# A change to a kernel

A Trainium2 kernel in raw Bass. Each change is traced through the code before it is run; then its result is given, and at the end why.

## The inputs

From the reference program:

~~~python
D_MODEL = 1024
BATCH = 1
SEQ = 512
DEPTH = 2
DEC_BATCH = 1
DEC_SEQ = 1024
PAST_LEN = 128
EPS = 1e-6
N_EVEN = (DEPTH + 1) // 2
N_ODD = DEPTH // 2
W_A = D_MODEL
S5_GROUP = 16
S5_GROUPS = W_A // S5_GROUP
S5_STATE = 64
MLA_HEADS = D_MODEL // 128
MLA_NOPE = 128
MLA_ROPE = 64
MLA_V = 128
W_B = MLA_HEADS * MLA_V
Q_LORA = (3 * D_MODEL) // 8
KV_LORA = D_MODEL // 4
ROPE_THETA = 10000.0
Q_BLOCK = 128
MLA_SCALE = (MLA_NOPE + MLA_ROPE) ** -0.5
W_C = D_MODEL
MLSTM_HEADS = 4
MLSTM_DH = W_C // MLSTM_HEADS
CONV_WIDTH = 3
CONV_PAD = CONV_WIDTH // 2
W_D = D_MODEL
GLA_HEADS = 4
GLA_DK_TOTAL = W_D // 2
GLA_DK = GLA_DK_TOTAL // GLA_HEADS
GLA_DV = W_D // GLA_HEADS
GATE_RANK = 16
GATE_TAU = 16.0
CHUNK = 64
EVEN_SPLITS = (W_A, W_A, Q_LORA, KV_LORA, MLA_ROPE, W_B)
IN_EVEN = sum(EVEN_SPLITS)
ODD_SPLITS = (W_C, W_C, W_C, W_C, 4 * MLSTM_HEADS, GLA_DK_TOTAL, GLA_DK_TOTAL, W_D, W_D, 2 * GATE_RANK)
IN_ODD = sum(ODD_SPLITS)
F32 = jnp.float32
~~~

## The kernel

This version passes the check below. Parts that the changes do not touch are left out, as marked.

~~~python
from contextlib import ExitStack
import math
import numpy as np
import concourse.bass as bass
from concourse import mybir
F32 = mybir.dt.float32
F32R = mybir.dt.float32r
ALU = mybir.AluOpType
ACT = mybir.ActivationFunctionType
AX_X = mybir.AxisListType.X
AX_XY = mybir.AxisListType.XY
P = 128
# ... lines 13 to 16 left out
NT = T // P
# ... lines 18 to 27 left out
CH = 8
# ... lines 29 to 38 left out
class Stage:
# ... lines 40 to 63 left out
    def ps(self, name, shape):
        return self.ctx.enter_context(self.nc.psum_tensor(f"{self.tag}_{name}", shape, F32))
# ... lines 66 to 124 left out
def even_front(nc, d, after):
    NPAIR = G5 // 2
    Q = 2 * NPAIR
    TC = CH * GC
    NC = NCS + NCP
    NB = NPAIR // 2
# ... lines 131 to 135 left out
    LEAD = 21
# ... lines 137 to 144 left out
    NG = len(order)
    last_group = {k: n + 1 for n, (k, c) in enumerate(order)}
    outs = []
    for n in range(NG):
        outs.append(("g", n))
        past = n + 1 - LEAD
        if past > 0 and past % PER == 1 and 1 <= past // PER <= NB:
            outs += [("y", 2 * (past // PER - 1) + j) for j in range(2)]
    place = {x: n for n, x in enumerate(outs)}
    def landed(x):
        n = place[x]
        return n % 4, 16 * (n // 4 + 1)
    with Stage(nc, "ef") as s:
# ... lines 158 to 162 left out
        stage = [s.sb(f"stage{k}", [P, 512]) for k in range(4)]
# ... lines 164 to 171 left out
        pwc = [s.sb(f"pwc{x}", [P, NB, CH + 1, 4]) for x in "ri"]
        pwb = [s.sb(f"pwb{x}", [P, NB, CH, 4]) for x in "ri"]
# ... lines 174 to 177 left out
        ut = [s.sb(f"ut{u}", [P, 4, NC]) for u in range(2)]
        wt = s.sb("wt", [P, 4, TC])
# ... lines 180 to 195 left out
        xt = [area[:, u * D:(u + 1) * D] for u in range(4)]
        hf = [area[:, (4 + u) * D:(5 + u) * D] for u in range(2)]
        sq = area[:, 6 * D:7 * D]
        pbase = 36 * NC + 1024
        small = area[:, pbase:pbase + 15 * Q].rearrange("p (k q) -> p k q", k=15)
# ... lines 201 to 212 stand in the diff
        sq_done, ms_done, rt_done, rs_done, xn_done, tp_done, hf_done, hi_done, lo_done = (
            s.sem(x) for x in ("sq_done", "ms_done", "rt_done", "rs_done", "xn_done", "tp_done", "hf_done", "hi_done", "lo_done"))
        w_in = s.sem("w_in")
        whi_done, wlo_done, grp_done, evac_done = (s.sem(x) for x in ("whi_done", "wlo_done", "grp_done", "evac_done"))
        out_done = [s.sem(f"out_done{k}") for k in range(4)]
        chain, sin_in, sin_out, tab_done, z_set = (s.sem(x) for x in ("chain", "sin_in", "sin_out", "tab_done", "z_set"))
        raw_in = [s.sem(f"raw_in{u}") for u in range(2)]
        ut_in = [s.sem(f"ut_in{u}") for u in range(2)]
        wt_in = s.sem("wt_in")
        bbd_done, bp_mul, bp_done, cp_mul, cp_done, tn_mul, tn_add, tn_done, tc_done = (
            s.sem(x) for x in ("bbd_done", "bp_mul", "bp_done", "cp_mul", "cp_done", "tn_mul", "tn_add", "tn_done", "tc_done"))
# ... lines 224 to 229 stand in the diff
            @block.sync
            def _(sp):
                def x_load(i):
                    if i >= 4:
                        sp.wait_ge(tp_done, i - 3)
# ... lines 235 to 252 left out
                def u_load(b):
# ... lines 254 to 259 left out
                    sp.dma_start(ut[b % 2][:, :, :].rearrange("p g n -> p (g n)"),
                                 d["uc"][k * P:(k + 1) * P, (b % 2) * 4 * NC:(b % 2 + 1) * 4 * NC]).then_inc(ut_in[b % 2], 16)
                def lag_store(b):
                    sp.wait_ge(row_copy, 2 * (b + 1))
                    sp.wait_ge(row_done, b + 1)
                    sp.dma_start(d["lagrow"][4 * b:4 * b + 4].rearrange("q c n -> (q c) n"),
                                 rows[:, :, :].rearrange("p l c -> p (l c)")).then_inc(lag_out, 16)
                def lag_load(b):
# ... lines 268 to 270 left out
                    for t in range(CH):
                        at = (CH - 1 - t) * GC
                        sp.dma_start(wt[t * GC:(t + 1) * GC, :, :],
                                     d["lagrow"][4 * b:4 * b + 4, :, at:at + TC].rearrange("g c n -> c g n")).then_inc(wt_in, 16)
# ... lines 275 to 292 left out
                for n in range(NG):
# ... lines 294 to 296 left out
                    if n >= LEAD and (n - LEAD) % PER == 0 and (n - LEAD) // PER <= NB:
                        b = (n - LEAD) // PER
                        if b == 0:
                            u_load(0)
                        if b + 2 < NB:
                            raw_load(b + 2)
                        if b + 1 < NB:
                            u_load(b + 1)
                    if n > LEAD and (n - LEAD) % PER == 1 and (n - LEAD) // PER < NB:
                        lag_store((n - LEAD) // PER)
                        lag_load((n - LEAD) // PER)
# ... lines 308 to 310 left out
                sp.wait_ge(y_mm, 2 * NB)
# ... lines 312 to 320 left out
            def _(pool):
# ... lines 322 to 351 left out
                for n in range(6, NG):
# ... lines 353 to 356 left out
                    if n == LEAD - 3:
                        pool.wait_ge(tab_done, 1)
                        decay(0)
                    if b >= 1 and (n - LEAD) % PER == 1 and b < NB:
# ... lines 361 to 366 left out
            def _(act):
# ... lines 368 to 383 left out
                def h_hi(i):
                    act.wait_ge(hf_done, 2 * (i + 1))
                    act.activation(hhi[:, :, i * P:(i + 1) * P], hf[i % 2].rearrange("p (k t) -> p k t", k=KT), ACT.Copy).then_inc(hi_done, 1)
                def store(x):
                    n = place[x]
                    src = stage[n % 4]
                    act.wait_ge(evac_done, n + 1)
# ... lines 391 to 402 left out
                    to, first = {"za": (d["za"], 8), "zb": (d["zb"], 16), "c": (d["q2"], 24), "kr": (d["q2"], 24)}[kind]
                    act.dma_start(to[(k - first) * P:(k - first + 1) * P, c * 512:(c + 1) * 512], src[:, :]).then_inc(out_done[n % 4], 16)
                def block_diag(b):
                    act.wait_ge(bp_done, 2 * (b + 1))
                    if b >= 2:
                        act.wait_ge(lag_mm, b - 1)
                    for h in range(2):
                        r = slice(64 * h, 64 * h + 64)
                        for x, sign in enumerate((1.0, -1.0)):
                            one = bp[r, x, 0, 0, TC - GC:TC]
                            both = bass.AP(one.tensor, one.offset, [one.ap[0], (TC + GC, 2), (TC, 2), (1, GC)])
# ... lines 414 to 417 left out
                        act.activation(tn[:, :, dr, :, to:to + NCP], tn[:, :, dr, :, c0:c0 + NCP], ACT.Copy).then_inc(tc_done, 1)
                def evac(x):
                    n = place[x]
                    if n >= 4:
# ... lines 422 to 432 stand in the diff
                    act.wait_ge(lag_mm, b + 1)
                    if b:
                        act.wait_ge(lag_out, 16 * b)
                    for to, dr, at in ((slice(0, 8), 1, slice(0, TC)), (slice(8, 15), 0, slice(GC, TC))):
                        act.activation(rows[:, to, :].rearrange("p l c -> p (l c)"), pk[64 * dr:64 * dr + 64, at], ACT.Copy).then_inc(row_copy, 1)
# ... lines 438 to 455 left out
                done = 2
                def catch_up(n, done):
                    while done < n:
                        evac(("g", done))
                        for k in [k for k in last_group if last_group[k] == done + 1 and k + 2 < NW]:
                            w_hi(k + 2)
                        done += 1
                    return done
                done = catch_up(4, done)
                act.wait_ge(s5_in, 112)
                act.activation(small[:, 3, :], small[:, 2, :], ACT.Exp).then_inc(sin_out, 1)
                done = catch_up(5, done)
                act.wait_ge(sin_in, 1)
                act.activation(small[:, 6, :], small[:, 4, :], ACT.Exp).then_inc(sin_out, 1)
                done = catch_up(6, done)
                act.wait_ge(sin_in, 2)
                act.activation(small[:, 9, :], small[:, 7, :], ACT.Sin).then_inc(sin_out, 1)
                act.activation(small[:, 10, :], small[:, 8, :], ACT.Sin).then_inc(sin_out, 1)
                done = catch_up(LEAD - 2, done)
# ... lines 475 to 481 stand in the diff
                        for j in range(2):
                            act.wait_ge(bt_mm, 2 * b + j + 1)
# ... lines 484 to 501 stand in the diff
                    act.wait_ge(after.first_in[k], 16)
                    act.activation(grouped(after.whi[:, k:k + 1, :]), by_group(after.wraw[:, k:k + 1, :]), ACT.Copy).then_inc(after.whi_done, 1)
                    act.wait_ge(after.raw_in[k % 4], 16 * (k // 4 + 1))
                    act.activation(after.ghi[:, k, :], after.raw[k % 4][:, :], ACT.Copy).then_inc(after.ghi_done, 1)
                done = catch_up(NG, done)
# ... lines 507 to 510 left out
            def _(dve):
# ... lines 512 to 525 left out
                def gains(i):
# ... lines 527 to 529 left out
                    for h in range(2):
                        dve.tensor_tensor(hf[i % 2][:, h * 512:(h + 1) * 512].rearrange("p (k t) -> p k t", k=4),
                                          tp[i % 2][:, h * 512:(h + 1) * 512].rearrange("p (k t) -> p k t", k=4),
                                          bc(gcol[:, 4 * h:4 * h + 4], 2, P), ALU.mult).then_inc(hf_done, 1)
# ... lines 534 to 619 left out
                def inputs(b):
# ... lines 621 to 630 left out
                    tmp = [tt_[x][:, 0:4 * TC] for x in range(2)]
# ... lines 632 to 653 left out
                def turns(b):
# ... lines 655 to 670 left out
                        for x, op in ((0, ALU.subtract), (1, ALU.add)):
                            dve.wait_ge(tn_mul, 8 * b + 4 * dr + 3 + x)
                            tt(out[x], out[x], tmp[x], op).then_inc(tn_add, 1)
                    for dr, c0 in ((0, NCP), (1, 0)):
                        dve.wait_ge(tn_add, 4 * b + 2 * dr + 2)
# ... lines 676 to 682 stand in the diff
                    dve.wait_ge(v_mm, p + 1)
                    if j == 0:
                        dve.wait_ge(tc_done, 2 * (b + 1))
                        dve.wait_ge(bp_done, 2 * (b + 2 if b + 1 < NB else NB))
                    else:
                        dve.wait_ge(cp_done, 2 * (b + 2 if b + 1 < NB else NB))
                    if p:
                        dve.wait_ge(rot_done, 2 * p)
                    for o, x, y in ((zz[:, 0, :, j, 1:NC], vr, c), (zz[:, 1, :, j, 1:NC], vi, c), (tmp[0], vi, sn), (tmp[1], vr, sn)):
                        tt(o, x, y, ALU.mult).then_inc(rot_mul, 1)
                    for x, op in ((0, ALU.add), (1, ALU.subtract)):
                        dve.wait_ge(rot_mul, 4 * p + 3 + x)
# ... lines 695 to 703 left out
                def lag_rows(b):
                    dve.wait_ge(row_copy, 2 * (b + 1))
                    if b:
                        dve.wait_ge(row_done, b)
                    dve.scalar_tensor_tensor(mid[:, :], ident4[:, :], dsk[:, 4 * b:4 * b + 1], pk[0:64, 0:GC],
                                             ALU.mult, ALU.add).then_inc(mid_done, 1)
                    dve.wait_ge(mid_done, b + 1)
                    tt(rows[:, 7, :], mid[:, :], rows[:, 7, :], ALU.add).then_inc(row_done, 1)
# ... lines 712 to 729 left out
                def weights(n):
                    k = (n + 2) // 3
                    if n % 3 == 1 and LATE <= k < NW:
                        w_lo(k)
                dve.wait_ge(z_set, 4)
# ... lines 735 to 747 stand in the diff
                    rotate(b, 1)
                    weights(first + 2)
                    scan(b)
# ... lines 751 to 757 stand in the diff
                    dve.wait_ge(after.ghi_done, k + 1)
                    tt(after.glo[:, k, :], after.raw[k % 4][:, :], after.ghi[:, k, :].bitcast(F32), ALU.subtract).then_inc(after.glo_done, 1)
            @block.tensor
            def _(pe):
                def flip(i):
                    pe.wait_ge(xn_done, i + 1)
                    if i >= 2:
                        pe.wait_ge(hf_done, 2 * (i - 1))
                    for k in range(KT):
                        mm = pe.transpose(tp[i % 2][:, k * P:(k + 1) * P], xt[i % 4][:, k * P:(k + 1) * P], ident[:, :])
                    mm.then_inc(tp_done, 1)
                def group(n):
# ... lines 770 to 779 stand in the diff
                        pe.matmul(out, ah, hlo[:, f, tc], start=False, stop=False)
                        mm = pe.matmul(out, al, hhi[:, f, tc], start=False, stop=(f == KT - 1))
                    mm.then_inc(grp_done, 1)
                def bt_flip(b):
                    for j in range(2):
                        pe.wait_ge(bp_done, 2 * (b + 1))
                        if b >= 2:
                            pe.wait_ge(evac_done, place[("y", 2 * (b - 2) + j)] + 1)
# ... lines 788 to 802 stand in the diff
                                at = 64 * dr + 32 * j
                                mm = pe.matmul(pk[at:at + 2 * GC, 0:TC], bbd[b % 2][:, x, dr, j, :],
                                               cp[b % 2][:, x, dr, j, dr * GC:dr * GC + TC], start=(x == 0), stop=(x == 1),
                                               skip_group_check=True)
                    mm.then_inc(lag_mm, 1)
                def chunk_in(b, j):
# ... lines 809 to 823 stand in the diff
                    pe.wait_ge(wt_in, 128 * (b + 1))
                    pe.wait_ge(hs_done, 2 * (b + 1))
                    pe.wait_ge(btr_done, 2 * min(b + 1, NB - 1) + 2)
# ... lines 827 to 835 stand in the diff
                                for g in range(2):
                                    r = slice(64 * g, 64 * g + 64)
                                    h = hs[r, x, dr, j, :] if dr == 0 else hs[r, x, dr, j, ::-1]
                                    end = x == 1 and dr == 1
                                    mm = pe.matmul(out[g], cp[b % 2][r, x, dr, j, at:at + TC], h, start=False, stop=end, skip_group_check=True)
# ... lines 841 to 848 left out
                group(1)
                flip(8)
                flip(9)
                group(2)
                flip(10)
# ... lines 854 to 860 stand in the diff
                        bt_flip(b)
                    group(n)
# ... lines 863 to 875 stand in the diff
                    group(n)
                pe.wait_ge(evac_done, place[("y", 2 * NB - 1)] + 1)
                for f in range(after.F0):
                    pe.wait_ge(after.w_ready, f + 1)
                    pe.wait_ge(after.glo_done, f + 1)
                    for h in range(2):
                        after.product(pe, f, h)
def glu(nc, d, start, after):
    NW, NG, KC = D // W256, 6, 5
# ... lines 885 to 888 left out
    with Stage(nc, "gl") as s:
# ... lines 890 to 900 left out
        s.sb("first", [P, 16 * D])
        ghi, glo = (g0hi, start.ghi, g2hi), (g0lo, start.glo, g2lo)
        raw, wraw, whi, wlo = start.raw, (start.wraw, w1raw), (start.whi, w1hi), (start.wlo, w1lo)
        ring = [s.ps(f"ring{k}", [P, 512]) for k in range(4)]
        acc = [s.ps(f"acc{u}", [P, 1024]) for u in range(2)]
# ... lines 906 to 917 left out
        def place(g):
# ... lines 919 to 924 left out
        with s.block() as block:
            @block.sync
            def _(sp):
# ... lines 928 to 934 left out
                def gated_in(g):
                    rows, cols = place(g)
# ... lines 937 to 952 left out
                for g in range(4, TG):
# ... lines 954 to 964 left out
                    if g == TG - 2:
                        sp.wait_ge(grp_done, 3 * NG)
                        sp.wait_ge(w_ready, made(2, 1))
                        for u, done in enumerate((after.first_in, after.second_in)):
                            sp.wait_ge(cf_out[u], 16)
                            sp.dma_start(after.cf[u][:, :, :], d["q2"][0:KC * P, cut(chunk[u])].rearrange("(k p) t -> p k t", p=P)).then_inc(done, 16)
# ... lines 971 to 995 left out
            def _(act):
# ... lines 997 to 1018 left out
                def gate(g):
# ... lines 1020 to 1022 left out
                    act.activation(sg[g % 2][:, :], start.bank[g] if g < 2 else ring[g % 4][:, :], ACT.Sigmoid).then_inc(sg_done, 1)
# ... lines 1024 to 1030 left out
                for g in range(TG):
                    if g >= 2:
                        gate(g)
                    if g:
                        rows, cols = place(g - 1)
# ... lines 1036 to 1043 left out
                rows, cols = place(TG - 1)
# ... lines 1045 to 1090 left out
            def _(pe):
# ... lines 1092 to 1106 left out
                for j in range(1, 3):
                    gh, gl = ghi[chunk[j]], glo[chunk[j]]
                    for f in range(KT):
                        pe.wait_ge(glo_done, j * KT + f + 1)
                        for h in range(2):
                            out, wc = ring[(2 * j + h) % 4][:, :], slice(h * P, (h + 1) * P)
# ... lines 1113 to 1117 left out
                for g in range(NG, TG):
# ... lines 1119 to 1125 left out
                    for f in range(KT):
                        pe.matmul(ring[g % 4][:, :], whi[u][:, f, wc], ghi[c][:, f, :], start=(f == 0), stop=False)
                        pe.matmul(ring[g % 4][:, :], whi[u][:, f, wc], glo[c][:, f, :], start=False, stop=False)
                        mm = pe.matmul(ring[g % 4][:, :], wlo[u][:, f, wc], ghi[c][:, f, :], start=False,
                                       stop=(f == KT - 1))
                    mm.then_inc(grp_done, 1)
def attention(nc, d, ahead, start):
# ... lines 1133 to 1142 left out
    def fillers(n):
# ... lines 1144 to 1147 left out
        elif r == 2:
            out = [("q", h, 0)]
        elif r == 3:
            out = [("k", h, 0)]
        elif r == 5 and h % 2 == 0:
            out = [("v", h // 2, b) for b in range(2)]
        elif r == 8 and h + 1 < HEADS:
            out = [("k", h + 1, 1), ("k", h + 1, 2)]
        elif r in (9, 10) and h + 1 < HEADS:
# ... lines 1157 to 1171 left out
    slot = {x: i for i, x in enumerate(ring_items)}
    made = {x: i + 1 for i, x in enumerate(proj)}
    roped = {x: i for i, x in enumerate([x for x in opening if x[0] == "r"])}
    with Stage(nc, "at") as s:
# ... lines 1176 to 1205 left out
        sc = [s.ps(f"sc{u}", [P, LS]) for u in range(2)]
        ring = [s.ps(f"ring{u}", [P, 512]) for u in range(3)]
        o = s.ps("o", [P, 512])
# ... lines 1209 to 1247 left out
        with s.block() as block:
            @block.sync
            def _(sp):
# ... lines 1251 to 1283 left out
                def place(m):
                    h, t, _ = tile_of(2 * m)
                    return slice(h * P, (h + 1) * P), slice(t * P, (t + 2) * P)
                def z_load(m):
                    rows, t = place(m)
# ... lines 1289 to 1291 left out
                def y_store(m):
                    rows, t = place(m)
# ... lines 1294 to 1406 left out
            def _(act):
# ... lines 1408 to 1430 left out
                def rope_swap(x):
# ... lines 1432 to 1435 left out
                    for a in range(2):
                        of, to = slice(64 * (1 - a), 64 * (2 - a)), slice(64 * a, 64 * (a + 1))
                        act.activation(r2[i % 2][to, :], ring[slot[x] % 3][of, :], ACT.Copy, scale=sign[of, :]).then_inc(swap_done, 1)
                def project_high(x):
                    act.wait_ge(pj_mm, made[x])
                    act.wait_ge(*reader(x))
                    act.activation(target(x, True), ring[slot[x] % 3][:, :], ACT.Copy).then_inc(ph_done, 1)
# ... lines 1443 to 1453 left out
                def turned_high(n, g):
# ... lines 1455 to 1458 left out
                    act.activation(pth[m % 2][:, 4 * g:4 * g + 4, n % 2, :],
                                   ring[slot["t", n, g] % 3][:, :].rearrange("p (c q) -> p c q", q=P), ACT.Copy).then_inc(hi_done, 1)
# ... lines 1461 to 1514 left out
            def _(dve):
# ... lines 1516 to 1524 left out
                def query_rope(x):
# ... lines 1526 to 1533 left out
                    tt(by_position(r1[u][:, :], c), by_position(ring[slot[x] % 3][:, :], c), table(0, c), ALU.mult).then_inc(rope_mul, 1)
# ... lines 1535 to 1537 left out
                def project_low(x):
                    dve.wait_ge(ph_done, made[x])
                    dve.wait_ge(*reader(x))
                    tt(target(x, False), ring[slot[x] % 3][:, :], target(x, True).bitcast(F32), ALU.subtract).then_inc(pl_done, 1)
# ... lines 1542 to 1555 left out
                def turned_low(n, g):
                    m = n // 2
                    dve.wait_ge(hi_done, before(n) + g + 1)
                    tt(ptl[m % 2][:, 4 * g:4 * g + 4, n % 2, :], ring[slot["t", n, g] % 3][:, :].rearrange("p (c q) -> p c q", q=P),
# ... lines 1560 to 1613 left out
            def _(pe):
                def free(x):
                    i = slot[x]
# ... lines 1617 to 1621 left out
                    elif was[0] == "r":
# ... lines 1623 to 1631 left out
                def project(x):
                    kind, h, c = x
                    free(x)
                    out = ring[slot[x] % 3]
# ... lines 1636 to 1651 left out
                def rope_group(x):
# ... lines 1653 to 1656 left out
                    sums(ring[slot[x] % 3][:, :],
                         [((rhi[p % 2][:, k, :], rlo[p % 2][:, k, :]), (chi[:, k, cut(c)], clo[:, k, cut(c)])) for k in range(3)]).then_inc(rope_mm, 1)
                def scores(n, c):
# ... lines 1660 to 1662 left out
                    if c == 0:
# ... lines 1664 to 1667 left out
                        elif r == 4:
                            pe.wait_ge(pl_done, made["q", h, 2])
                        elif r == 8:
# ... lines 1671 to 1675 left out
                    elif n == 1:
# ... lines 1677 to 1685 left out
                def turn(n, g):
# ... lines 1687 to 1691 left out
                    for c in range(4):
                        mm = pe.transpose(ring[slot["t", n, g] % 3][:, c * P:(c + 1) * P].bitcast(F32R), prr[n % 3][:, (4 * g + c) * P:(4 * g + c + 1) * P], identr[:, :])
                    mm.then_inc(tr_done, 1)
                def values(m, half):
                    h, t, (t0, ln) = tile_of(2 * m)
                    nb = ln // P
                    if half == 0:
# ... lines 1699 to 1701 left out
                        elif m % 6 == 4:
# ... lines 1703 to 1727 left out
class FirstPass:
    NT1 = 3
    KO = 2 * D // P
    def __init__(self, nc, outer, tag, w_out, yt, even):
# ... lines 1732 to 1736 left out
        with Stage(nc, tag) as s:
# ... lines 1738 to 1742 left out
            if not even:
# ... lines 1744 to 1748 left out
                third, self.tmp, first, second = (s.ps(x, [P, D]) for x in ("acc2", "tmp", "acc0", "acc1"))
                self.acc = [first, second, third]
# ... lines 1751 to 1790 left out
class OddStart:
    NT0 = 4
    def __init__(self, outer):
# ... lines 1794 to 1796 left out
        (self.sq_done, self.ms_done, self.rt_done, self.rs_done, self.xn_done, self.tp_done, self.hf_done, self.hi_done,
         self.lo_done) = (outer.sem(x) for x in ("sq_done", "ms_done", "rt_done", "rs_done", "xn_done", "tp_done", "hf_done",
# ... lines 1799 to 1842 left out
def out_projection(nc, d, tag, pre, post, segments, even, odd=None):
    KO, NT1, order = pre.KO, pre.NT1, pre.order
    LAST = 4
    segs, first = [], 0
    for x, out, t0, n in segments:
        segs += [(x, out, first + i) for i in range(n)]
        first += n
    total = first
# ... lines 1851 to 1853 left out
    with Stage(nc, tag) as s:
# ... lines 1855 to 1863 left out
        else:
            lastw = s.sb("lastw", [P, 4, D], F32R)
            s.sb("first", [P, 4 * D])
# ... lines 1867 to 1877 left out
        if even:
            pre.acc = [s.ps(f"acc{u}", [P, D]) for u in range(3)]
            pre.tmp = s.ps("tmp", [P, D])
# ... lines 1881 to 1888 left out
        if odd:
# ... lines 1890 to 1893 left out
            odd.first = acc[0][:, 0:512]
            odd.h0, odd.w01 = (hhi, hlo), (hwhi, hwlo)
            odd.stage, odd.stagew = ([w[:, k, 1, :] for k in range(4)] for w in (w1raw, w1words))
# ... lines 1897 to 1907 left out
        with s.block() as block:
            @block.sync
            def _(sp):
# ... lines 1911 to 1936 left out
                def h_load(i):
# ... lines 1938 to 1942 left out
                    elif i:
# ... lines 1944 to 1987 left out
            def _(act):
# ... lines 1989 to 1995 left out
                def h_hi(i):
                    act.wait_ge(odd.hf_done, 2 * (i + 1))
# ... lines 1998 to 2036 left out
            def _(dve):
# ... lines 2038 to 2045 left out
                def gains(i):
# ... lines 2047 to 2049 left out
                    for h in range(2):
                        dve.tensor_tensor(hx[i % 2][:, h * 512:(h + 1) * 512].rearrange("p (k t) -> p k t", k=4),
                                          acc[0][:, h * 512:(h + 1) * 512].rearrange("p (k t) -> p k t", k=4),
                                          bc(hgcol[:, 4 * h:4 * h + 4], 2, P), ALU.mult).then_inc(odd.hf_done, 1)
# ... lines 2054 to 2086 left out
            def _(pe):
                def flip(i):
# ... lines 2089 to 2092 left out
                    else:
                        pe.wait_ge(odd.hf_done, 2 * i)
# ... lines 2095 to 2097 left out
                def first_group():
                    pe.wait_ge(odd.wlo_done, 1)
                    pe.wait_ge(odd.lo_done, OddStart.NT0)
                    out = odd.first
# ... lines 2102 to 2141 left out
def odd_front(nc, d, start, cell):
# ... lines 2143 to 2153 left out
    NG = len(order)
# ... lines 2155 to 2168 left out
    place = {x: i for i, x in enumerate(outs)}
# ... lines 2170 to 2179 left out
    def slot(n):
        h, r = divmod(n - START, SPAN)
        return (h, r) if 0 <= h < GH else (None, None)
# ... lines 2183 to 2198 left out
    with Stage(nc, "of") as s:
# ... lines 2200 to 2234 left out
        stage, stagew, ahead = start.stage, start.stagew, start.raw23
# ... lines 2236 to 2253 left out
        ring = [s.ps(f"ring{k}", [P, 512]) for k in range(3)]
        pk = s.ps("pk", [P, 1024])
        po = s.ps("po", [P, 1024])
        pa = s.ps("pa", [P, 512])
        cs = cell.cs
        cell.bank = [pk[:, 512:1024], po[:, 512:1024], pa[:, :], po[:, 0:512], pk[:, 0:512]]
        tp = [pk, po]
        kb = [pk[:, 0:512], pk[:, 512:1024]]
# ... lines 2262 to 2264 left out
        xn_done, tp_done, hf_done, hi_done, lo_done = start.xn_done, start.tp_done, start.hf_done, start.hi_done, start.lo_done
        w_in, whi_done, wlo_done, grp_done = start.w_in, start.whi_done, start.wlo_done, start.grp_done
        t_mm, evac_done = s.sem("t_mm"), s.sem("evac_done")
# ... lines 2268 to 2285 left out
        with s.block() as block:
            @block.sync
            def _(sp):
# ... lines 2289 to 2393 left out
                for n in range(6, NG):
# ... lines 2395 to 2397 left out
                    h, r = slot(n)
# ... lines 2399 to 2425 left out
            def _(pool):
# ... lines 2427 to 2437 left out
                done = 4
                for n in range(NG):
                    while done < NW and done <= order[n][0] + 1:
                        w_lo(done)
                        done += 1
# ... lines 2443 to 2459 left out
            def _(act):
# ... lines 2461 to 2476 left out
                def h_hi(i):
                    act.wait_ge(hf_done, 2 * (i + 1))
                    act.activation(hhi[i // 4][:, :, i % 4 * P:(i % 4 + 1) * P], hf[i % 2].rearrange("p (k t) -> p k t", k=KT), ACT.Copy).then_inc(hi_done, 1)
                def store(i):
# ... lines 2481 to 2484 left out
                    src = stage[i % 4]
                    act.wait_ge(evac_done, i + 1)
# ... lines 2487 to 2494 left out
                def evac(x):
                    i = place[x]
# ... lines 2497 to 2508 left out
                    act.activation(stage[i % 4][:, :], ring[i % 3][:, :] if i else start.first, func, scale=GK ** -0.5 if name == "q" else 1.0).then_inc(evac_done, 1)
# ... lines 2510 to 2556 left out
                def value_out(h, m):
                    a, n, nx, first = steps[m]
# ... lines 2559 to 2564 left out
                def state_out(h, m):
                    a, n, nx, first = steps[m]
# ... lines 2567 to 2619 left out
                for n in range(len(OUT_AT) + 1, NG):
                    h, r = slot(n)
# ... lines 2622 to 2656 left out
            def _(dve):
# ... lines 2658 to 2666 left out
                def gains(i):
# ... lines 2668 to 2670 left out
                    for h in range(2):
                        tt(hf[i % 2][:, h * 512:(h + 1) * 512].rearrange("p (k t) -> p k t", k=4),
                           tp[i % 2][:, h * 512:(h + 1) * 512].rearrange("p (k t) -> p k t", k=4),
                           bc(gcol[:, 4 * h:4 * h + 4], 2, P), ALU.mult).then_inc(hf_done, 1)
                def negatives(h, i):
# ... lines 2676 to 2681 left out
                    elif i == 0 and h:
# ... lines 2683 to 2701 left out
                def advance(h, m):
                    a, n, nx, first = steps[m]
# ... lines 2704 to 2709 left out
                    if first:
# ... lines 2711 to 2815 left out
                for x_, tps in enumerate((pk, po)):
# ... lines 2817 to 2851 left out
            def _(pe):
                def flip(i):
                    pe.wait_ge(xn_done, i + 1)
                    if i >= NT0 + 2:
                        pe.wait_ge(hf_done, 2 * (i - 1))
# ... lines 2857 to 2859 left out
                def group(n, part=(0, KT)):
                    k, c = order[n]
                    i = place[("g", n)]
                    if part[0] == 0:
                        pe.wait_ge(wlo_done, k + 1)
                        pe.wait_ge(lo_done, 4 * (c + 1))
                        if i >= 3:
                            pe.wait_ge(evac_done, i - 2)
                    out = ring[i % 3][:, :]
# ... lines 2869 to 2879 left out
                def turn_group(n):
                    i, j = place[("t", n)], place[("g", n)]
                    if not any(turned(x) for x in range(n)):
                        pe.wait_ge(words_set, 1)
                    pe.wait_ge(evac_done, max(j + 1, i - 2))
                    for b in range(4):
                        mm = pe.transpose(ring[i % 3][:, b * P:(b + 1) * P].bitcast(F32R), stagew[j % 4][:, b * P:(b + 1) * P], identw[:, :])
                    mm.then_inc(t_mm, 1)
                def gates(h, i):
                    a, c = divmod(i, 3)
                    pe.wait_ge(w2_done, 2 * (h + 1))
                    if h == 0:
                        pe.wait_ge(lr_done, 1)
                        pe.wait_ge(hf_done, 2 * NT)
                    if i >= 2:
                        pe.wait_ge(x_done, 6 * h + i - 1)
                    elif h:
                        pe.wait_ge(tv_done, NS * h)
                    pe.matmul(kb[i % 2], w2[:, a, :], lr[:, c * 512:(c + 1) * 512], start=True, stop=True).then_inc(pre_mm, 1)
                def key_flip(h, m):
                    a, n, nx, first = steps[m]
# ... lines 2901 to 2908 left out
                def key_value(h, m):
                    a, n, nx, first = steps[m]
# ... lines 2911 to 2945 left out
                def gate_flip(x_):
# ... lines 2947 to 2952 left out
                    for n in range(NT):
                        mm = pe.transpose((pk, po)[x_][:, n * 64:(n + 1) * 64], (g_c, g_e)[x_][:, n * P:(n + 1) * P], ident[0:64, 0:64])
# ... lines 2955 to 2985 left out
                for n in range(6, NG):
# ... lines 2987 to 2990 left out
                    h, r = slot(n)
# ... lines 2992 to 3023 left out
def mlstm(nc, d, ahead, start):
    NC, CW_ = LS // W256, W256
# ... lines 3026 to 3047 left out
        for dr in states_of(j):
# ... lines 3049 to 3064 left out
    slot = {x: i for i, x in enumerate(ring_items)}
    OZ = 8
    with Stage(nc, "mh") as s:
# ... lines 3068 to 3082 left out
        s.sb("first", [P, 7 * D + 512])
# ... lines 3084 to 3092 left out
        ring = [s.ps(f"ring{u}", [P, 512]) for u in range(4)]
        pf = [s.ps(f"pf{u}", [P, 2, 512]) for u in range(2)]
# ... lines 3095 to 3108 left out
        o_mm, den_done, r_done, hf_done = (s.sem(x) for x in ("o_mm", "den_done", "r_done", "hf_done"))
# ... lines 3110 to 3113 left out
        def at_ring(*item):
            return ring[slot[item] % 4][:, :]
# ... lines 3116 to 3125 left out
        with s.block() as block:
# ... lines 3127 to 3270 left out
            def _(act):
# ... lines 3272 to 3330 left out
                def square(g):
                    n = number(*blocks[g % NH])
                    act.wait_ge(hf_done, 2 * (g + 1))
# ... lines 3334 to 3425 left out
            def _(dve):
# ... lines 3427 to 3470 left out
                def outputs(g):
# ... lines 3472 to 3483 left out
                    dve.tensor_scalar(hh[:, n, :], pf[u][:, 0, 0:MD], w[:, 4:5], None, ALU.mult).then_inc(hf_done, 1)
                    dve.wait_ge(hf_done, 2 * g + 1)
                    dve.scalar_tensor_tensor(hh[:, n, :], pf[u][:, 1, 0:MD], w[:, 5:6], hh[:, n, :], ALU.mult, ALU.add).then_inc(hf_done, 1)
# ... lines 3487 to 3570 left out
            def _(pe):
                def free(*item):
                    i = slot[item]
# ... lines 3574 to 3582 left out
                    elif kind == "s":
                        h, j = x
                        pe.wait_ge(p_done, 2 * NH * h + (4 * (j + 1) if j < NC else 2 * (NC + j + 1)))
                    elif kind == "x":
                        h, j = x
                        pe.wait_ge(xa_done, NX * h + max(done_x[dr, j] for dr in states_of(j)))
                    elif kind == "d":
# ... lines 3590 to 3594 left out
                    elif kind == "w":
                        pe.wait_ge(wtl_done, 2 * x[0] + x[1] + 1)
                    elif kind == "m":
# ... lines 3598 to 3606 left out
                def scores(h, i):
                    if slot["s", h, i] == 3:
# ... lines 3609 to 3622 left out
                def turn_keys(h, j):
                    if slot["x", h, j] == 3:
# ... lines 3625 to 3659 left out
                def products(g):
# ... lines 3661 to 3663 left out
                    x, first = (0, 2 * seg) if sample else (1, 0)
# ... lines 3665 to 3671 left out
                    if g >= 2:
                        pe.wait_ge(hf_done, 2 * (g - 1))
                    for dr, js in ((0, range(0, i + 1)), (1, range(i, nb))):
# ... lines 3675 to 3677 left out
                        for j in js:
                            mm = pe.matmul(out, pp[b - i + j][:, at_:at_ + P], v[x][:, first + j, :],
# ... lines 3680 to 3697 left out
                for h in range(MH):
# ... lines 3699 to 3720 left out
                    else:
# ... lines 3722 to 3728 left out
                        for u in range(2):
                            pe.wait_ge(hf_done, 2 * (NH * h + 11 + u))
# ... lines 3731 to 3849 left out
~~~

## The check

Each version is built for the chip and then run in the instruction-level simulator with its race detector on. The run must end, and the outputs must be finite and agree with the reference within bounds. A version can fail by a data race, a semaphore race, a deadlock, NaN or inf, wrong values, a read of memory that it has not written, or a refusal by the build. The simulator fills memory that was never written with NaN and refuses most reads of bytes that still belong to an earlier tile.

## Change 1, to the kernel above

~~~diff
--- before.py
+++ after.py
@@ -201,12 +201,15 @@
         pt = [area[:, pbase + (15 + 4 * k) * Q:pbase + (19 + 4 * k) * Q].rearrange("p (k q) -> p k q", k=4) for k in range(4)]
         pw = [area[:, 9 * x * Q:9 * (x + 1) * Q].rearrange("p (k q) -> p k q", k=9) for x in range(2)]
         pc = [area[:, (18 + 8 * x) * Q:(26 + 8 * x) * Q].rearrange("p (k q) -> p k q", k=8) for x in range(2)]
-        ring = [s.ps(f"ring{k}", [P, 512]) for k in range(3)]
+        pq = s.ps("pq", [P, 1024])
         pv = s.ps("pv", [P, 1024])
+        ring0 = s.ps("ring0", [P, 512])
         tq = s.ps("tq", [P, 1024])
-        pk = s.ps("pk", [P, 512])
+        ring1 = s.ps("ring1", [P, 512])
+        ring = [ring0, ring1, pq[:, 0:512]]
         tp = [pv, tq]
         pb = [tq[:, 0:512], tq[:, 512:1024]]
+        pk = pb[1][:, 2 * NC:2 * NC + TC]
         after.bank = pb
         const_in, s5_in, warm_set, warm_done, words_set = (s.sem(x) for x in ("const_in", "s5_in", "warm_set", "warm_done", "words_set"))
         x_in = [s.sem(f"x_in{u}") for u in range(4)]
@@ -224,6 +227,10 @@
         bt_mm, btr_done, lag_mm, row_copy, mid_done, row_done, lag_out, v_mm, rot_mul, rot_done = (
             s.sem(x) for x in ("bt_mm", "btr_done", "lag_mm", "row_copy", "mid_done", "row_done", "lag_out", "v_mm", "rot_mul", "rot_done"))
         rho_done, scan_done, po_mul, hs_done, y_mm = (s.sem(x) for x in ("rho_done", "scan_done", "po_mul", "hs_done", "y_mm"))
+        def slot(n):
+            return n % 3 if n < LEAD else (n - LEAD) % 2
+        def arrivals(j):
+            return (pv, pq)[j][:, :].rearrange("p (d n) -> p d n", d=2)
         def step_of(n):
             return (n - LEAD) // PER if n >= LEAD else -1
         with s.block() as block:
@@ -422,11 +429,13 @@
                         act.wait_ge(out_done[n % 4], 16 * (n // 4))
                     if x[0] == "y":
                         act.wait_ge(y_mm, x[1] + 1)
+                        if x[1] % 2:
+                            act.wait_ge(lag_mm, min(x[1] // 2 + 2, NB))
                         act.activation(stage[n % 4][:, 0:2 * NC], pb[x[1] % 2][:, 0:2 * NC], ACT.Gelu_apprx_tanh).then_inc(evac_done, 1)
                     else:
                         act.wait_ge(grp_done, x[1] + 1)
                         func = ACT.Silu if tiles[order[x[1]][0]][0] in ("za", "zb") else ACT.Copy
-                        act.activation(stage[n % 4][:, :], ring[x[1] % 3][:, :], func).then_inc(evac_done, 1)
+                        act.activation(stage[n % 4][:, :], ring[slot(x[1])][:, :], func).then_inc(evac_done, 1)
                     if n:
                         store(outs[n - 1])
                 def lag_copy(b):
@@ -475,7 +484,6 @@
                 act.wait_ge(z_set, 4)
                 block_diag(0)
                 done = catch_up(LEAD, done)
-                lag_copy(0)
                 for b in range(NB + 1):
                     first = LEAD + b * PER
                     if b < NB:
@@ -484,18 +492,18 @@
                             if b:
                                 act.wait_ge(v_mm, 2 * b - 1 + j)
                             act.activation(btr[j].rearrange("p x n -> p (x n)"), pb[j], ACT.Copy).then_inc(btr_done, 1)
+                    done = catch_up(first + 1, done)
                     if b < NB:
                         turn_copy(b)
-                    done = catch_up(first + 1, done)
                     if b:
                         for j in range(2):
                             evac(("y", 2 * (b - 1) + j))
+                    if b < NB:
+                        lag_copy(b)
                     done = catch_up(first + 2, done)
                     if b + 1 < NB:
                         block_diag(b + 1)
                     done = catch_up(first + 3, done)
-                    if b + 1 < NB:
-                        lag_copy(b + 1)
                     done = catch_up(first + 4, done)
                 for k in range(KT):
                     done = catch_up(NG if k > 1 else NG - 1, done)
@@ -676,7 +684,7 @@
                         dve.memset(tn[:, 0, dr, :, c0:c0 + 1], 0.0).then_inc(tn_done, 1)
                 def rotate(b, j):
                     p = 2 * b + j
-                    v = pv[:, :].rearrange("p (d n) -> p d n", d=2)
+                    v = arrivals(j)
                     vr, vi = v[:, :, 0:NC - 1], v[:, :, NC:2 * NC - 1]
                     c, sn = (tn[:, x, :, j, 1:NC] for x in range(2))
                     tmp = [tt_[x][:, 0:2 * NC].rearrange("p (d n) -> p d n", d=2)[:, :, 1:NC] for x in range(2)]
@@ -735,13 +743,13 @@
                 inputs(0)
                 outputs(0)
                 turns(0)
-                lag_rows(0)
                 for b in range(NB):
                     first = LEAD + PER * b
                     if b + 1 < NB:
                         inputs(b + 1)
                     weights(first)
                     rotate(b, 0)
+                    lag_rows(b)
                     if b + 1 < NB:
                         outputs(b + 1)
                     weights(first + 1)
@@ -751,7 +759,6 @@
                     unrotate(b)
                     weights(first + 3)
                     if b + 1 < NB:
-                        lag_rows(b + 1)
                         turns(b + 1)
                 weights(LEAD + PER * NB)
                 for k in range(KT):
@@ -770,10 +777,11 @@
                     k, c = order[n]
                     pe.wait_ge(wlo_done, k + 1)
                     pe.wait_ge(lo_done, 4 * (c + 1))
-                    if n >= 3:
-                        pe.wait_ge(evac_done, place[("g", n - 3)] + 1)
+                    back = 3 if n < LEAD else 2
+                    if n >= back:
+                        pe.wait_ge(evac_done, place[("g", n - back)] + 1)
                     tc = slice(c * 512, (c + 1) * 512)
-                    out = ring[n % 3][:, :]
+                    out = ring[slot(n)][:, :]
                     for f in range(KT):
                         ah, al = whi[k % 2][:, f, :], wlo[k % 2][:, f, :]
                         pe.matmul(out, ah, hhi[:, f, tc], start=(f == 0), stop=False)
@@ -788,15 +796,16 @@
                         if b == 0:
                             pe.wait_ge(hf_done, 2 * NT)
                             pe.wait_ge(words_set, 1)
+                        elif j == 1:
+                            pe.wait_ge(row_copy, 2 * b)
+                            pe.wait_ge(row_done, b)
                         for x in range(4):
                             mm = pe.transpose(pb[j][:, x * P:(x + 1) * P].bitcast(F32R), bpw[:, x // 2, x % 2, j, :], identw[:, :])
                         mm.then_inc(bt_mm, 1)
                 def lag(b):
                     pe.wait_ge(cp_done, 2 * (b + 1))
                     pe.wait_ge(bbd_done, 4 * (b + 1))
-                    if b:
-                        pe.wait_ge(row_copy, 2 * b)
-                        pe.wait_ge(row_done, b)
+                    pe.wait_ge(btr_done, 2 * (b + 1))
                     for x in range(2):
                         for dr in range(2):
                             for j in range(2):
@@ -809,15 +818,18 @@
                     p = 2 * b + j
                     pe.wait_ge(btr_done, p + 1)
                     pe.wait_ge(ut_in[b % 2], 16 * (b // 2 + 1))
-                    if p:
-                        pe.wait_ge(rot_mul, 4 * p)
+                    if p >= 2:
+                        pe.wait_ge(rot_mul, 4 * (p - 1))
+                    elif j == 0:
+                        pe.wait_ge(hf_done, 2 * NT)
                     else:
-                        pe.wait_ge(hf_done, 2 * NT)
+                        pe.wait_ge(evac_done, place[("g", LEAD - 1)] + 1)
+                    v = arrivals(j)
                     for dr in range(2):
                         for x in range(2):
                             for g in range(2):
                                 u = ut[b % 2][:, 2 * j + g, :] if dr == 0 else ut[b % 2][:, 2 * j + g, ::-1]
-                                mm = pe.matmul(pv[64 * g:64 * g + 64, dr * 512 + x * NC:dr * 512 + (x + 1) * NC],
+                                mm = pe.matmul(v[64 * g:64 * g + 64, dr, x * NC:(x + 1) * NC],
                                                btr[j][:, 2 * x + dr, 64 * g:64 * g + 64], u, start=True, stop=True, skip_group_check=True)
                     mm.then_inc(v_mm, 1)
                 def chunk_out(b):
@@ -827,9 +839,11 @@
                     if b + 1 == NB:
                         pe.wait_ge(evac_done, place[("y", 2 * b - 1)] + 1)
                     for j in range(2):
+                        for g in range(2):
+                            pe.matmul(pb[g][:, j * NC:(j + 1) * NC], wt[:, 2 * j + g, :], ut[b % 2][:, 2 * j + g, :], start=(j == 0),
+                                      stop=False, skip_group_check=True)
+                    for j in range(2):
                         out = [pb[g][:, j * NC:(j + 1) * NC] for g in range(2)]
-                        for g in range(2):
-                            pe.matmul(out[g], wt[:, 2 * j + g, :], ut[b % 2][:, 2 * j + g, :], start=True, stop=False, skip_group_check=True)
                         for x in range(2):
                             for dr in range(2):
                                 at = GC * (1 - dr)
@@ -854,7 +868,6 @@
                 flip(11)
                 for n in range(3, LEAD):
                     group(n)
-                lag(0)
                 n = LEAD
                 for b in range(NB + 1):
                     if b < NB:
@@ -863,13 +876,11 @@
                     if b:
                         chunk_out(b - 1)
                     if b < NB:
+                        lag(b)
                         chunk_in(b, 0)
+                        chunk_in(b, 1)
                     group(n + 1)
-                    if b < NB:
-                        chunk_in(b, 1)
                     group(n + 2)
-                    if b + 1 < NB:
-                        lag(b + 1)
                     group(n + 3)
                     n += PER
                 for n in range(n, NG):
~~~

### Trace

1. The hunks in order:
 - Allocation: `ring` of three, `pv`, `tq`, `pk` become `pq` (2 banks), `pv` (2), `ring0`, `tq` (2), `ring1`. `ring[2]` is now `pq[:, 0:512]`, and `pk` is a column slice of `pb[1]`.
 - New helpers `slot(n)` and `arrivals(j)`.
 - ACT `evac`: odd y items also wait on `lag_mm`; groups read `ring[slot(...)]`.
 - ACT loop: the early `lag_copy(0)` goes, `turn_copy(b)` moves after the first catch-up, `lag_copy(b)` follows the y evacuations.
 - DVE: `rotate` reads `arrivals(j)`; `lag_rows(b)` follows `rotate(b, 0)`.
 - PE: `group` waits back 3 or 2; `bt_flip` j=1 waits `row_copy`/`row_done`; `lag` waits `btr_done`; `chunk_in` has new waits and targets; `chunk_out` puts both wt products first with `start=(j == 0)`; the loop runs `lag(b)`, `chunk_in(b, 0)`, `chunk_in(b, 1)` in a row.

2. Shapes and banks. The printed flips reach tile 11, so NT = 12 and T = 1536; with CH = 8 that suggests NC = 192 (NCS and NCP are not printed). GC = 16 gives TC = 128. `pk` is then columns 384 to 512, ending exactly at the bank's edge. The banks are 2+2+1+2+1 = 8, the whole of PSUM. Before, `tq` followed 3+2 = 5 banks; now it follows 2+2+1 = 5. So `after.bank = pb`, which `glu` reads as `start.bank`, stays in banks 5 and 6.

3. Ring reuse. Groups 18, 19, 20 use slots 0, 1, 2. Group 21 uses slot 0 and waits for evacuation of g19, which on ACT's in-order queue follows g18, slot 0's last user. Group 22 uses slot 1 and waits for g20, past g19. Group 23 uses slot 0 and waits for g21, its exact predecessor. Later ones alternate two slots with back 2. ACT uses the same `slot`.

4. Does `chunk_in(0, 1)` overwrite `ring[2]` while ACT reads it? The last slot-2 group is 20 = LEAD-1, and p=1 takes `pe.wait_ge(evac_done, place[("g", LEAD - 1)] + 1)`. The read is over. For p=0, `pv` is `tp[0]` and `hf_done` 2*NT covers DVE's last read.
 From p=2, `rot_mul` 4*(p-1) covers the four multiplies of rotation p-2, the last reader of the same tensor. p=2 waits 4, p=3 waits 8, p=31 waits 120. The later subtract and add in `rotate` use `rot_mul` as their operands' gate; the reads of `vr, vi` printed are those four multiplies. DVE can read `pv` while PE fills `pq`, in different banks.

5. Now bank `pb[1]`, shared by transposes, y and `pk`. PE order in trip b: `bt_flip(b)`, `group`, `chunk_out(b-1)`, `lag(b)`.
 Trip 0: `bt_flip(0)` writes all 512 columns after `hf_done`; ACT copies to `btr`; `lag(0)` waits `btr_done` 2, so no ACT read is in flight. ACT's `lag_copy(0)` waits `lag_mm` 1; DVE's `lag_rows(0)` waits `row_copy` 2, so ACT has finished with the bank.
 Trip 1: `bt_flip(1)` j=1 waits `row_copy` 2 and `row_done` 1. `row_done` follows `mid_done`, after the DVE read. `chunk_out(0)` waits `btr_done` 2*min(1, NB-1)+2 = 4, past the second copy. `lag(1)` follows on PE.

6. Could ACT read y in `pb[1]` while `lag(1)` writes `pk` there? The PSUM page of the Trainium skill makes that a collision even at disjoint columns. y item 1 waits `lag_mm` min(0+2, NB) = 2, that is, `lag(1)` complete. A middle y, 2*(b-1)+1, waits b+1. ACT's `lag_copy(b)` comes afterwards on its own queue. Even y items read `pb[0]`, which `lag` does not touch.

7. Trip 2: `bt_flip(2)` waits evacuation of y0 for j=0, and of y1 plus `row_copy` 4 and `row_done` 2 for j=1. For trip 1, `pb[0]` needs no y wait since none exists; its `btr` copy was awaited by `lag(0)` and `chunk_in(0, 1)`.

8. Last trip, b = NB: there is no flip. What keeps `chunk_out(NB-1)` off the DVE and ACT reads of `pk`? It waits `wt_in` 128*NB. Those eight loads follow `lag_store(NB-1)` on SP, which waits `row_copy` 2*NB and `row_done` NB. The explicit wait for y 2*(NB-1)-1 covers the y reads. The last odd y waits min(NB+1, NB) = NB, which is reachable. `after.product` waits for y 2*NB-1.

9. Written bits. In `lag`, each (dr, j) owns one 32-partition quadrant, x=0 starts and x=1 accumulates, with nothing between in that quadrant; y's bits are cleared but its sums are complete. In `chunk_out`, j=0 with start writes all 128 partitions of each bank and clears the bank. j=1 without start finds clear bits in columns NC to 2*NC and overwrites. No later start falls inside the two open groups. `pk`'s data is already consumed by then: `wt_in` for that b shows it. The two g halves use different row tiles but different banks.

10. Does the new order deadlock? Trip b: `lag(b)` needs `cp_done` 2(b+1) and `bbd_done` 4(b+1), made by `outputs(b)` and `block_diag(b)` in trip b-1 or earlier. `outputs(b)` now stands behind `lag_rows(b-1)`, which needs `lag_copy(b-1)`, which needs `lag(b-1)` and `lag_out` 16*(b-1); all belong to the previous trip.
 ACT's `turn_copy(b)` stands behind evacuation of g(first), whose group precedes `lag(b)` and needs only earlier weights. `rotate(b, 0)` then gets `tc_done`; `chunk_in(b, 0)` does not need it. `hs_done` for `chunk_out(b)` comes from DVE's trip b, fed by both `chunk_in` calls, now issued without waiting for a rotation of the same trip.

11. Groups against evacuations: group(first+2) needs g(first), evacuated at ACT's first catch-up. Group(first+3) needs g(first+1), which sits behind the odd y and `lag_copy(b)`; both need only `lag(b)`, already issued. The next first needs g(first+2), behind `block_diag(b+1)`, fed by `inputs(b+1)` at the start of DVE's trip.
 Weights: `weights(22)` makes k=8 for group 24 = first+3; it now waits behind `lag_rows(0)`, which needs only `lag(0)`. No cycle results. SP's waits in `u_load` and the weight loads are left out; the printed order gives no dependency on something later.

12. Names and semaphores. `pk` is now an access pattern; its printed uses only slice it, as `pb` is sliced. `v[64*g:64*g+64, dr, ...]` slices within the 512 columns of d, so each matmul stays in one bank. DVE still reads one PSUM tensor per instruction. Each semaphore touched by the change keeps its incrementing engine and count. `btr` reuse: copy b waits `v_mm` 2b-1+j, exactly the reader of trip b-1. `rows` is rewritten only after `lag_out` 16*b, and `bbd[b % 2]` after `lag_mm` b-1.

13. Weighing: nothing printed fails. The riskiest new access is ACT's y read in `pb[1]` beside `lag`'s write of `pk`; `act.wait_ge(lag_mm, min(x[1] // 2 + 2, NB))` closes it. The PE side is closed by `row_copy`/`row_done` in `bt_flip`, and by `wt_in` at the end. The remaining doubt lies in the waits left out on SP and in `inputs`/`outputs`. The forecast is that this version passes.

Verdict before the run: it passes the check (chance of passing: 83 in 100).

### Result

The version passed the check. It also gave the right result on a Trainium2 chip.

## Why change 1 passed

A near version failed with a data race:

~~~text
PsumBankConflict: PSUM bank conflict (core 0): PE WRITE(ef_pq) and the earlier Activation READ(ef_pq) both use PSUM bank 1, partitions 0-31, and nothing orders them: the earlier instruction is Activation instruction #103 and engine PE is only synchronized with Activation instructions through #97.
Prior Instruction I-955 : ACT Activation out=[dt.float32@ef_rows_set+128:[[240, 64], [1, 112]]] in=[dt.float32@ef_pq_set+528:[[1024, 64], [1, 112]], 0, 1, 0] func=ActivationFunctionType.Copy  update:S[ef_row_copy]++1
[cut]
~~~

From that version to this one:

~~~diff
--- before.py
+++ after.py
@@ -208,7 +208,7 @@
         ring1 = s.ps("ring1", [P, 512])
         ring = [ring0, ring1, pq[:, 0:512]]
-        pk = pq[:, 512:1024]
         tp = [pv, tq]
         pb = [tq[:, 0:512], tq[:, 512:1024]]
+        pk = pb[1][:, 2 * NC:2 * NC + TC]
         after.bank = pb
         const_in, s5_in, warm_set, warm_done, words_set = (s.sem(x) for x in ("const_in", "s5_in", "warm_set", "warm_done", "words_set"))
@@ -231,6 +231,5 @@
             return n % 3 if n < LEAD else (n - LEAD) % 2
         def arrivals(j):
-            v = (pv, pq)[j][:, :].rearrange("p (d n) -> p d n", d=2)
-            return v if j == 0 else v[:, :, TC:512]
+            return (pv, pq)[j][:, :].rearrange("p (d n) -> p d n", d=2)
         def step_of(n):
             return (n - LEAD) // PER if n >= LEAD else -1
@@ -431,4 +430,6 @@
                     if x[0] == "y":
                         act.wait_ge(y_mm, x[1] + 1)
+                        if x[1] % 2:
+                            act.wait_ge(lag_mm, min(x[1] // 2 + 2, NB))
                         act.activation(stage[n % 4][:, 0:2 * NC], pb[x[1] % 2][:, 0:2 * NC], ACT.Gelu_apprx_tanh).then_inc(evac_done, 1)
                     else:
@@ -796,4 +797,7 @@
                             pe.wait_ge(hf_done, 2 * NT)
                             pe.wait_ge(words_set, 1)
+                        elif j == 1:
+                            pe.wait_ge(row_copy, 2 * b)
+                            pe.wait_ge(row_done, b)
                         for x in range(4):
                             mm = pe.transpose(pb[j][:, x * P:(x + 1) * P].bitcast(F32R), bpw[:, x // 2, x % 2, j, :], identw[:, :])
@@ -802,7 +806,5 @@
                     pe.wait_ge(cp_done, 2 * (b + 1))
                     pe.wait_ge(bbd_done, 4 * (b + 1))
-                    if b:
-                        pe.wait_ge(row_copy, 2 * b)
-                        pe.wait_ge(row_done, b)
+                    pe.wait_ge(btr_done, 2 * (b + 1))
                     for x in range(2):
                         for dr in range(2):
~~~

The easiest place to break is the lag rows `pk`: ACT and DVE still read them after PE has moved on. PE now issues `lag(b)`, `chunk_in(b, 0)`, `chunk_in(b, 1)` in a row, and `chunk_in` waits for no `row_copy`.

The near version had `pk = pq[:, 512:1024]`, while its `arrivals(1)` put the d=1 half in the same bank at columns from TC on. The message shows ACT's row copy reading `ef_pq_set+528` for 112 columns, which is 512 + GC up to 512 + TC. The PE write is not identified further; likely it is `chunk_in(b, 1)` at dr=1. Disjoint columns did not help. The PSUM page's rule, which the message enforces, is one engine per bank and quadrant at a time. In the kernel before the change `pk` had a tensor of its own.

Here `pk = pb[1][:, 2 * NC:2 * NC + TC]` takes the rows out of `pq`. The next PE write to that bank is `bt_flip(b+1)` at j=1, which waits for `row_copy` and `row_done`. In the last trip, which has no flip, `chunk_out` waits for `wt_in`, which stands behind `lag_store`, which waits for both. The y reads sharing the bank are held by `act.wait_ge(lag_mm, min(x[1] // 2 + 2, NB))`.

The trace in hindsight. The forecast was right. Steps 5 to 8 decided it, with step 4 for `pq`.

Step 11 is false in two places. "which needs only `lag(0)`": `lag_rows(0)` waits for `row_copy` 2, made by ACT's `lag_copy(0)` behind the evacuation of group 21 and `turn_copy(0)`. "both need only `lag(b)`": the odd y also waits for `y_mm`, and `lag_copy(b)` for `lag_out` 16*b. These come from work issued earlier, so the absence of a cycle stands. Step 10 is loose in the same way. "needs only earlier weights" leaves out that `group` also waits for `lo_done` and for the evacuation two groups back, and stands behind `bt_flip(b)`. `lag_out` 16*(b-1) comes from `lag_store(b-2)`, one trip before "the previous trip". Both are again earlier work.

Step 2's NC = 192 and the remark on SP in step 11 rested on left-out lines. The near message's 528 and 112 fit GC = 16 and TC = 128. The pass settles the doubt about the unprinted SP, `inputs` and `outputs` waits for the check; the chip gave the right result as well.

To carry over. When a PSUM buffer is moved into a bank with another user, list every engine that touches that bank, disjoint columns included, and find the wait between each late reader and the next PE write there. Do this again wherever PE instructions have been brought closer together.
